# A change to a kernel

A Trainium2 kernel in raw Bass. Each change is traced through the code before it is run; then its result is given, and at the end why.

## The inputs

From the reference program:

~~~python
D_MODEL = 1024
BATCH = 1
SEQ = 256
DEPTH = 2
DEC_BATCH = 8
DEC_SEQ = 1
PAST_LEN = 256
PAGE_SIZE = 128
N_A_LAYERS = DEPTH // 2
N_B_LAYERS = DEPTH - N_A_LAYERS
N_DENSE = (DEPTH + 1) // 2
N_MOE = DEPTH // 2
GLA_HEADS = 4
GLA_KEY_DIM = D_MODEL // 2
GLA_VAL_DIM = D_MODEL
GLA_DK = GLA_KEY_DIM // GLA_HEADS
GLA_DV = GLA_VAL_DIM // GLA_HEADS
GLA_GATE_RANK = 16
GLA_GATE_NORM = 16.0
GLA_CHUNK = 64
GLA_IN_DIM = 2 * GLA_KEY_DIM + 2 * GLA_VAL_DIM + GLA_GATE_RANK
SB_HEADS = 16
SB_HEAD_DIM = D_MODEL // SB_HEADS
SB_QBLOCK = 128
SB_BIAS_INIT = -7.0
D_FF = 2816
N_EXPERTS = 8
TOP_K = 2
D_FF_EXPERT = 3584
EPS = 1e-6
kernel_name = "yoco_gla_stickbreaking_adaln_decoder_step"
~~~

The reference program's inputs, by name, type and shape:

~~~text
x_prompt: float32 [1, 256, 1024]
x_sample: float32 [8, 1, 1024]
cache_k: float32 [20, 128, 16, 64]
cache_v: float32 [20, 128, 16, 64]
state_gla: float32 [1, 8, 4, 128, 256]
page_table: int32 [8, 2]
c_prompt: float32 [1, 1024]
c_sample: float32 [8, 1024]
ada_w: float32 [2, 1024, 6144]
ada_b: float32 [2, 6144]
norm_mix: float32 [2, 1024]
norm_ffn: float32 [2, 1024]
gla_w_in: float32 [1, 1024, 3088]
gla_w_gate2: float32 [1, 16, 512]
gla_b_gate: float32 [1, 512]
gla_norm: float32 [1, 256]
gla_w_out: float32 [1, 1024, 1024]
kv_norm: float32 [1024]
kv_ada_w: float32 [1024, 2048]
kv_ada_b: float32 [2048]
kv_w: float32 [1024, 2048]
sb_w_q: float32 [1, 1024, 1024]
sb_b: float32 [1, 16]
sb_w_out: float32 [1, 1024, 1024]
ffn_w_gate_up: float32 [1, 1024, 5632]
ffn_w_down: float32 [1, 2816, 1024]
moe_w_router: float32 [1, 1024, 8]
moe_b_router: float32 [1, 8]
moe_w_gate_up: float32 [1, 8, 1024, 7168]
moe_w_down: float32 [1, 8, 3584, 1024]
final_norm: float32 [1024]
final_ada_w: float32 [1024, 2048]
final_ada_b: float32 [2048]
~~~

## The kernel

This version passes the check below. Parts that the changes do not touch are left out, as marked.

~~~python
from contextlib import ExitStack
import concourse.bass as bass
from concourse import mybir
ALU = mybir.AluOpType
ACT = mybir.ActivationFunctionType
AX = mybir.AxisListType
F32 = mybir.dt.float32
F32R = mybir.dt.float32r
U32 = mybir.dt.uint32
I32 = mybir.dt.int32
P = 128
D = 1024
KC = D // P
TP = 256
NB = 8
T = TP + NB
TT = 3
TOK = [P, P, NB]
NC9 = 1 + NB
# ... lines 20 to 22 left out
NCH = TP // C
HALF = C // 2
# ... lines 25 to 30 left out
EPS = 1e-6
EXP_CAP = 43.0
S0 = 4
RING = 3
UNITS = 4
QUART = 1024
AHEAD = UNITS - 1
CAP = 128
TURN_ROWS_AT, SPLIT_ROWS_AT, GATE_ROWS_AT = 66, 70, 40
# ... lines 40 to 46 stand in the diff
SHIFT = {MIX0: 0, FFN0: 24, KV: 96, MIX1: 48, FFN1: 72, FINAL: 112}
SCALE = {MIX0: 8, FFN0: 32, KV: 104, MIX1: 56, FFN1: 80, FINAL: 120}
GAIN = {MIX0: 0, FFN0: 16, KV: 32, MIX1: 8, FFN1: 24, FINAL: 40}
GATE = {MIX0: 16, FFN0: 40, MIX1: 64, FFN1: 88}
GLA_GAIN, GLA_BIAS, VEC_B = 48, 50, 54
ADA_ORDER = [*range(16), *range(24, 28), *range(16, 24), *range(28, 32)]
ADA_GROUPS = ((0, (0, 1)), (4, (2, 3)), (16, (4, 5)), (18, (4, 5)), (20, (6, 7)), (22, (6, 7)), (28, (2, 3)))
BEHIND_SUMS = {FFN0: 16, MIX1: 18, KV: 20}
ADA_STARTS = [start for start, _ in ADA_GROUPS]
ADA_BANKS = [[banks for start, banks in ADA_GROUPS if start <= i][-1][i % 2] for i in range(len(ADA_ORDER))]
ADA_NEEDED = {MIX0: 4, FFN0: 12, MIX1: 16, KV: 20, FFN1: 26, FINAL: 32}
# ... lines 58 to 94 left out
def build(nc, A, O, cap=CAP):
    y_prompt, y_sample, k_prompt, v_prompt, gla_prompt, k_sample, v_sample, gla_sample = O
    ctx = ExitStack()
    with ctx:
# ... lines 99 to 107 left out
        mod = sb("mod", [P, P, NC9])
        gain = sb("gain", [P, 6, KC, NC9])
        vec_a = sb("vec_a", [P, P])
        vec_b = sb("vec_b", [P, VEC_B])
        rstd = sb("rstd", [P, T])
# ... lines 113 to 119 left out
        ones = sb("ones", [P, P])
        neg_after = sb("neg_after", [P, P])
        before = sb("before", [P, P])
# ... lines 123 to 130 left out
        psum = ctx.enter_context(nc.psum_tensor("psum", [P, 8 * 512], F32))
        pb = [psum[:, i * 512:(i + 1) * 512] for i in range(8)]
        stages = ctx.enter_context(ExitStack())
        def st_sb(stage, name, shape, dt=F32):
            return stage.enter_context(nc.sbuf_tensor(name, shape, dt))
        hh = st_sb(stages, "hh", [P, KC, T], F32R)
        hl = st_sb(stages, "hl", [P, KC, T], F32R)
        stage = ExitStack()
        big = st_sb(stage, "big", [P, 24, T])
# ... lines 140 to 151 left out
        crow, at = piece(0, [NC9, D])
        csilu, at = piece(at, [NC9, D])
# ... lines 154 to 157 left out
        ke, _ = piece(at, [P, GH, TP])
# ... lines 159 to 165 left out
        qe, at = piece(at, [P, GH, TP])
# ... lines 167 to 177 left out
        k_rows, at = piece(at, [P, NB, DK])
        restart, _ = piece(at, [P, TP])
        rows_kv, at = piece(at, [P, 3 * P])
        ss_o, at = piece(at, [P, 2 * GH + 1])
        assert at <= WORK, at
        o_s, _ = piece(at - (2 * GH + 1) - 3 * P - NB * DK, [P, DV])
        flat = lambda v: v.rearrange("p a b -> p (a b)")
# ... lines 185 to 190 stand in the diff
        act_lo = st_sb(stage, "act_lo", [P, FFC, T], F32R)
        silu_a = st_sb(stage, "silu_a", [P, 2, T])
        act32 = st_sb(stage, "act32", [P, 2, T])
        zero_rows = st_sb(stage, "zero_rows", [P, D])
        stage.close()
        stage = ExitStack()
        kvq = st_sb(stage, "kvq", [P, 24, T])
# ... lines 198 to 209 left out
        rows_s = pb[4][:, TP:TP + KC * NB].rearrange("p (k b) -> p k b", b=NB)
# ... lines 211 to 267 left out
        def sel(b):
            return ident[0:NB, b:b + 1].to_broadcast([NB, P])
        S = {}
# ... lines 271 to 273 left out
        named("consts", "c_zero", "small_loaded", "c_loaded", "x_loaded", "vec_turned", "vec_kept",
              "c_silu", "c_turned", "c_kept",
              "x_turned", "x_kept", "hi_ready", "lo_ready", "unit_used", "ada_done", "ada_copied", "ada_turned",
              "ada_kept", "gains_ready", "squared", "ss_done", "ms_ready", "root_ready", "scaled", "h_ready", "hs_ready",
              "hh_ready", "hsh_ready", "hsl_ready", "hl_ready", "kept_act", "kept_dve", "silu_done", "act_step", "dve_step",
# ... lines 279 to 366 left out
        def _(eng):
            eng.dma_start(crow[0:1, :], A["c_prompt"]).then_inc(S["c_loaded"], 16)
            eng.dma_start(crow[1:NC9, :], A["c_sample"]).then_inc(S["c_loaded"], 16)
# ... lines 370 to 432 left out
        def _(eng):
            eng.memset(ones[:], 1.0).then_inc(S["consts"], 1)
# ... lines 435 to 493 left out
            eng.wait_ge(S["hl_ready"], (IN_FFN + 1) * KC)
# ... lines 495 to 500 left out
            eng.tensor_scalar(sixty_fourth[:], ones[:], 1.0 / 64, None, ALU.mult).then_inc(S["att_consts"], 1)
# ... lines 502 to 513 left out
            eng.wait_ge(S["hl_ready"], (IN_KV + 1) * KC)
# ... lines 515 to 582 left out
        def _(eng):
            eng.wait_ge(S["consts"], 11 + STRIPS)
            eng.wait_ge(S["c_silu"], 1)
            for k in range(KC):
                last = eng.transpose(pb[5][:, k * 16:k * 16 + NC9], csilu[:, k * P:(k + 1) * P], ident[0:NC9, 0:NC9])
            last.then_inc(S["c_turned"], 1)
            eng.wait_ge(S["x_loaded"], 16 * TT)
            for k in range(KC):
                if k >= 2:
                    eng.wait_ge(S["x_kept"], k - 1)
# ... lines 593 to 603 left out
            def ada(lo, hi, ends=False):
                for u in range(lo, hi):
                    i, j = u // 4, u % 4
                    if j == 0 and i >= 1 and i in ADA_STARTS:
                        eng.wait_ge(S["ada_kept"], i)
                    elif j == 0 and i >= 2:
                        eng.wait_ge(S["ada_kept"], i - 1)
                    if j == 1:
                        landed(eng, "ada", i)
                    if j % 2 == 1:
                        for g in range(STRIPS):
                            k = (j // 2) * STRIPS + g
                            last = eng.matmul(pb[ADA_BANKS[i]][g * STRIP:(g + 1) * STRIP, :], c_pad[:, k, :],
                                              cols8(slot("ada", i))[:, k, :], start=j == 1, stop=j == 3)
                            if j == 3:
                                last.then_inc(S["ada_done"], 1)
                    if j == 1 and i not in ADA_STARTS:
                        ada_turn(i - 1)
                if ends:
                    ada_turn(hi // 4 - 1)
            eng.wait_ge(S["c_kept"], 1)
            ada(0, 4)
# ... lines 626 to 637 stand in the diff
                    eng.wait_ge(S[who], value)
            def three(to, wh, wl, ah, al, start, stop):
                eng.matmul(to, wh, ah, start=start, stop=False)
                eng.matmul(to, wh, al, start=False, stop=False)
                return eng.matmul(to, wl, ah, start=False, stop=stop)
            def project(kind, n_tiles, m, first=0, then=None):
                for i in range(first, n_tiles):
                    for j in range(4):
# ... lines 646 to 649 left out
                        for k in range(KC):
                            if i == 0 and j == 0:
                                if k == 0 and m in SHORT_IN:
                                    eng.wait_ge(S["hsl_ready"], SHORT_IN.index(m) + 1)
                                eng.wait_ge(S["hl_ready"], m * KC + k + 1)
                            last = three(pb[n % 4][:, 0:T], wh[:, k, :], wl[:, k, :], hh[:, k, :], hl[:, k, :],
                                         k == 0, k == KC - 1)
                        last.then_inc(S["unit_used"], 1)
                        if then:
                            then(4 * i + j)
# ... lines 660 to 668 stand in the diff
            eng.wait_ge(S["r_kept"], 1)
            for g in range(GH):
                last = eng.matmul(pb[4 + g][:, 0:T], w_gate2[:, g * DK:(g + 1) * DK], rT[:], start=True, stop=True)
            last.then_inc(S["gate_done"], 1)
            def turn_v(t):
                eng.wait_ge(S["kept_act"], 16)
                eng.wait_ge(S["decayed"], 6)
                if t == 1:
                    eng.wait_ge(S["v_kept"], 1)
                for j in range(8):
                    eng.transpose(pb[4 + j // 4][:, (j % 4) * P:(j % 4 + 1) * P], big[:, 8 + j, t * P:(t + 1) * P], ident[:])
# ... lines 680 to 694 left out
            def turn_kv_s():
                eng.wait_ge(S["scores_kept"], 1)
                for g in range(GH):
                    to = pb[7][g * STRIP:(g + 1) * STRIP, :]
                    eng.matmul(to[:, 0:P], big[:, GH + g, T - STRIP:T], ident[:], start=True, stop=True)
                    for a in range(2):
                        last = eng.matmul(to[:, (a + 1) * P:(a + 2) * P], big[:, 8 + 2 * g + a, T - STRIP:T], ident[:], start=True, stop=True)
# ... lines 702 to 758 left out
            project("gla_in", 6, IN_GLA, first=1, then=lambda i: i in AFTER_IN and AFTER_IN[i][0](*AFTER_IN[i][1:]))
# ... lines 760 to 782 left out
            eng.wait_ge(S["ada_kept"], 16)
# ... lines 784 to 817 left out
            eng.wait_ge(S["ada_kept"], 20)
# ... lines 819 to 822 left out
            def behind_kv(i):
                if i == 0:
                    ada_turn(21)
                if i in TURN_AFTER:
                    if TURN_AFTER[i] == 0:
                        eng.wait_ge(S["ada_kept"], 22)
# ... lines 829 to 857 left out
            def values(g):
                eng.wait_ge(S["p_exp"], g + 1)
                eng.wait_ge(S["hl_ready"], IN_SB_OUT * KC + g)
# ... lines 861 to 882 left out
            def own_rows(i, done):
                eng.wait_ge(S["own_ready"], i + 1)
                eng.wait_ge(S["hl_ready"], IN_SB_OUT * KC + done)
# ... lines 886 to 932 left out
            eng.wait_ge(S["hs_ready"], FFN1 + 1)
            for k in range(KC):
                eng.wait_ge(S["h_ready"], LONG_NO[FFN1] * KC + k + 1)
# ... lines 936 to 1009 left out
            with eng.Else():
                eng.wait_ge(S["ada_kept"], 32)
# ... lines 1012 to 1017 left out
                for n, row in enumerate((mod[:, GATE[FFN1]:GATE[FFN1] + KC, 0], gain[:, FINAL, :, 0],
                                         mod[:, SHIFT[FINAL]:SHIFT[FINAL] + KC, 0])):
# ... lines 1020 to 1079 left out
                eng.matmul(pb[7][:, 0:NB], ones[:], squares_s[:], start=True, stop=True).then_inc(S["sum_s"], 1)
                eng.wait_ge(S["hs_final"], 1)
                for k in range(KC):
                    last = eng.transpose(pb[5 + k // 4][0:NB, k % 4 * P:(k % 4 + 1) * P], h[:, k, TP:T], ident[:])
                last.then_inc(S["hs_turned"], 1)
        @block.scalar
        def _(eng):
            steps = [0]
            def link(ins):
                steps[0] += 1
                ins.then_inc(S["act_step"], 1)
                eng.wait_ge(S["act_step"], steps[0])
            def split(m, late=False):
# ... lines 1093 to 1100 left out
                eng.copy(unit(w_hi, kind, m, ks), quarter(slot(kind, i), kind, m % 4, ks)).then_inc(S["hi_ready"], 1)
# ... lines 1102 to 1108 left out
            eng.copy(c_pad[:, :, 0:NC9], pb[5][:, 0:P].rearrange("p (k c) -> p k c", c=16)[:, :, 0:NC9]).then_inc(S["c_kept"], 1)
            def ada_copy(i):
                eng.wait_ge(S["ada_done"], STRIPS * (i + 1))
                if i >= 2:
                    eng.wait_ge(S["ada_turned"], i - 1)
                eng.copy(ada_row[:, i % 2, :], pb[ADA_BANKS[i]]).then_inc(S["ada_copied"], 1)
            def first_splits(kind):
                for m in range(AHEAD):
                    split(UNIT_AT[kind, 0] + m, late=True)
            def ada(lo, hi, ends=False):
                for u in range(lo, hi):
                    i, j = u // 4, u % 4
                    if j == 0 and i not in ADA_STARTS:
# ... lines 1122 to 1128 stand in the diff
                    eng.preload_act_table_set("sqrt_and_others")
                for k in range(KC if m in ROOT_NO else 0):
                    if after:
                        eng.wait_ge(after[0], after[1] - KC + k + 1)
                    eng.activation(h[:, k, :], x[:, k, :], ACT.Square).then_inc(S["squared"], 1)
                ada(*during or (0, 0))
                eng.wait_ge(S["gains_ready"], m + 1)
                if m in ROOT_NO:
                    eng.wait_ge(S["ms_ready"], ROOT_NO[m] + 1)
                    eng.activation(rstd[:], rstd[:], ACT.Sqrt).then_inc(S["root_ready"], 1)
                else:
                    eng.wait_ge(S["unit_used"], UNIT_AT["sb_q", 1] + 4)
                if m in SHORT:
                    eng.wait_ge(S["hs_ready"], m + 1)
                    eng.copy(hh[:, :, TP:T], h[:, :, TP:T]).then_inc(S["hsh_ready"], 1)
                    for k in range(KC):
                        eng.wait_ge(S["scaled"], m * KC + k + 1)
                        eng.activation(hh[:, k, 0:TP], h[:, k, 0:TP], ACT.Identity,
                                       bias=mod[:, SHIFT[m] + k, 0:1]).then_inc(S["hh_ready"], 1)
                        if k == 3:
                            ada_copy(BEHIND_SUMS[m])
                    ada_copy(BEHIND_SUMS[m] + 1)
                    return
                for k in range(KC + 1):
                    if k < KC:
                        eng.wait_ge(S["scaled"], m * KC + k + 1)
                        eng.activation(h[:, k, 0:TP], h[:, k, 0:TP], ACT.Identity, bias=mod[:, SHIFT[m] + k, 0:1],
                                       scale=gain[:, m, k, 0:1]).then_inc(S["h_ready"], 1)
                    if splits and k >= 1:
                        eng.wait_ge(S["h_ready"], LONG_NO[m] * KC + k)
                        if k == 1:
                            eng.wait_ge(S["hs_ready"], m + 1)
                        eng.copy(hh[:, k - 1, :], h[:, k - 1, :]).then_inc(S["hh_ready"], 1)
            def block(kind, i):
                u = UNIT_AT[kind, i // 4] + i % 4
                split(u + AHEAD)
                eng.wait_ge(S["unit_used"], u + 1)
                return pb[BLOCK_AT[kind, i] % 4][:, 0:T]
# ... lines 1167 to 1175 stand in the diff
                eng.preload_act_table_set("natural_log_exp_and_others")
                eng.wait_ge(S["gate_done"], 1)
                for g in range(GH):
                    eng.activation(la[:, g, :], pb[4 + g][:, 0:T], ACT.Identity, bias=vec_b[:, GLA_BIAS + g:GLA_BIAS + g + 1])
                    last = eng.activation(t_abs[:, g, :], pb[4 + g][:, 0:T], ACT.Abs,
                                          bias=vec_b[:, GLA_BIAS + g:GLA_BIAS + g + 1])
                link(last)
                link(eng.activation(t_abs, t_abs, ACT.Exp, scale=-1.0))
                eng.activation(t_abs, t_abs, ACT.Ln, bias=1.0).then_inc(S["log_sig"], 1)
            ends = cum.rearrange("p (u s) t -> p u s t", s=2)[:, :, 1, HALF - 1]
            factors = ((qd, qd), (kd, kd), (qo, qo), (ko, ko),
                       (qe, cum.rearrange("p u t -> p (u t)").rearrange("p (h t) -> p h t", h=GH)),
                       (ke, ke), (dec, ends), (ea[:], la[:, :, TP:T]))
            def keep_v(t):
                eng.wait_ge(S["v_turned"], t + 1)
                eng.copy(vtok[:, t, 0:512], pb[4])
                eng.copy(vtok[:, t, 512:D], pb[5])
                eng.copy(ktok[:, t, :], pb[6]).then_inc(S["v_kept"], 1)
            for i in range(24):
                if i == 4:
                    log_sigmoid()
                if 11 <= i < 19:
                    if i == 11:
                        eng.wait_ge(S["args_ready"], 1)
                    eng.activation(*factors[i - 11], ACT.Exp, scale=1.0 / 16.0).then_inc(S["exps_ready"], 1)
                got = block("gla_in", i)
                if i < 4:
                    ins = eng.activation(big[:, i, :], got, ACT.Copy, scale=float(DK) ** -0.5)
                else:
                    ins = eng.copy(big[:, i, :], got)
# ... lines 1206 to 1208 left out
                if i == 22:
                    eng.wait_ge(S["kvs_turned"], 1)
                    eng.copy(rows_kv, pb[7][:, 0:3 * P]).then_inc(S["kvs_kept"], 1)
            def scale_o(t):
                eng.wait_ge(S["o_done"], t + 1)
                got = [pb[4 + 2 * t + g // 2][:, (g % 2) * DV:(g % 2 + 1) * DV] for g in range(GH)]
                for g in range(GH):
                    last = eng.activation(o_tok[:, t, g * DV:(g + 1) * DV], got[g], ACT.Square, accum_out=ss_o[:, t * GH + g:t * GH + g + 1])
                link(last)
                root = ss_o[:, t * GH:(t + 1) * GH]
                eng.activation(root, root, ACT.Sqrt, bias=tiny[:], scale=1.0 / DV).then_inc(S["o_root"], 1)
                eng.wait_ge(S["o_rstd"], t + 1)
                for g in range(GH):
                    last = eng.activation(o_tok[:, t, g * DV:(g + 1) * DV], got[g], ACT.Copy, scale=ss_o[:, t * GH + g:t * GH + g + 1])
                last.then_inc(S["o_scaled"], 1)
            ada(16, 28)
            eng.preload_act_table_set("sqrt_and_others")
# ... lines 1226 to 1228 left out
            eng.activation(big[:, 16:24, :], big[:, 16:24, :], ACT.Silu).then_inc(S["out_gates"], 1)
            eng.preload_act_table_set("sqrt_and_others")
            by_half = lambda v, t: v[:, :, t * P:(t + 1) * P]
            for b in range(NB):
                ada(32 + 4 * b, 36 + 4 * b)
                if b in (4, 6):
                    t = b // 6
                    eng.wait_ge(S["o_gated"], 2 * t + 2)
                    eng.copy(by_half(hh, t), by_half(h, t)).then_inc(S["o_hi"], 1)
            ada_copy(15)
            eng.wait_ge(S["os_done"], STRIPS * NB)
            root = ss_o[:, 2 * GH:2 * GH + 1]
            link(eng.activation(o_s, pb[4][:, 0:DV], ACT.Square, accum_out=root))
            eng.activation(root, root, ACT.Sqrt, bias=tiny[:], scale=1.0 / DV).then_inc(S["o_root"], 1)
            eng.wait_ge(S["o_rstd"], 3)
            eng.activation(o_s, pb[4][:, 0:DV], ACT.Copy, scale=root).then_inc(S["os_scaled"], 1)
            eng.wait_ge(S["o_gated"], 6)
            eng.copy(hh[:, :, TP:T], h[:, :, TP:T]).then_inc(S["hh_ready"], KC)
            first_splits("gla_out")
            split_during("gla_out", 2)
            norm(FFN0, after=(S["kept_dve"], empt[BLOCK_AT["gla_out", 7]][1]))
# ... lines 1250 to 1252 left out
            for i in range(FFC + 1):
# ... lines 1254 to 1259 left out
                if i >= 1:
                    eng.wait_ge(S["kept_dve"], empt[BLOCK_AT["ffn_up", 2 * i - 2]][1])
                    eng.copy(act_hi[:, i - 1, :], act32[:, (i - 1) % 2, :]).then_inc(S["act_hi_ready"], 1)
            split_during("ffn_down", 6)
            norm(MIX1, after=(S["kept_dve"], empt[BLOCK_AT["ffn_down", 7]][1]))
            eng.wait_ge(S["att_consts"], 4 + 2 * STRIPS)
            for i in range(8):
                eng.activation(kvq[:, 16 + i, :], block("sb_q", i), ACT.Copy, scale=float(SD) ** -0.5).then_inc(S["kept_act"], 1)
            norm(KV)
            eng.wait_ge(S["qs_turned"], 1)
            eng.copy(qs_tok[:, 0:512], pb[4][0:NB, :])
            eng.copy(qs_tok[:, 512:D], pb[5][0:NB, :]).then_inc(S["qs_kept"], 1)
            def keep_kv(i):
                t, q = TURNS[i]
                eng.wait_ge(S["kv_turned"], i + 1)
                eng.copy(kvtok[0:TOK[t], t, q * 512:(q + 1) * 512], pb[6 + i % 2][0:TOK[t], :]).then_inc(S["kv_kept"], 1)
            for i in range(16):
                eng.copy(kvq[:, i, :], block("kv", i)).then_inc(S["kept_act"], 1)
# ... lines 1278 to 1283 left out
            def soft(g):
# ... lines 1285 to 1290 left out
                eng.activation(lg, lg, ACT.Ln, bias=1.0).then_inc(S["soft_ready"], 1)
# ... lines 1292 to 1294 left out
            for g in range(G + 1):
# ... lines 1296 to 1300 left out
                if g >= 1:
                    eng.wait_ge(S["pv_done"], g)
                    eng.copy(hh[:, g - 1, 0:TP], pb[4][:, 0:TP]).then_inc(S["hh_ready"], 1)
                if g in ADA_DURING:
                    ada(4 * ADA_DURING[g], 4 * ADA_DURING[g] + 4, ends=g == G - 1)
                if g == 1:
                    eng.wait_ge(S["abs_s"], 1)
                    link(eng.activation(ls, ls, ACT.Exp, scale=-1.0))
                    eng.activation(ls, ls, ACT.Ln, bias=1.0).then_inc(S["soft_s"], 1)
# ... lines 1310 to 1315 left out
            eng.copy(hh[:, :, TP:T], rows_s).then_inc(S["os_hi"], 1)
# ... lines 1317 to 1320 left out
            eng.copy(lg8[:], pb[4][0:NE, 0:T]).then_inc(S["lg_kept"], 1)
            eng.preload_act_table_set("natural_log_exp_and_others")
            for i in range(2 * TT):
                t, a = i // 2, i % 2
                eng.wait_ge(S["h_tok_turned"], i + 1)
                eng.copy(h_tok[0:TOK[t], t, a * 512:(a + 1) * 512], pb[6 + i % 2][0:TOK[t], :]).then_inc(S["h_tok_kept"], 1)
# ... lines 1327 to 1331 left out
            with eng.If(busiest > cap):
                eng.wait_ge(S["gateT_done"], 1)
                eng.copy(gateT[:], pb[4][0:NE, 0:T]).then_inc(S["gateT_kept"], 1)
                for e in range(NE):
                    eng.wait_ge(S["gbc_done"], e + 1)
                    eng.copy(gate_bc[:, e, :], pb[6 + e % 2][:, 0:T]).then_inc(S["gbc_kept"], 1)
# ... lines 1338 to 1342 left out
                norm(FINAL, splits=False)
                for i in range(6):
                    t, a = i // 2, i % 2
                    eng.wait_ge(S["y_turned"], i + 1)
                    eng.copy(ytok[0:TOK[t], t, a * 512:(a + 1) * 512], pb[4 + i % 2][0:TOK[t], :]).then_inc(S["y_kept"], 1)
            with eng.Else():
                for i in range(4):
                    eng.wait_ge(S["once_turned"], i + 1)
                    eng.copy(x_tok[:, i // 2, i % 2 * 512:(i % 2 + 1) * 512], pb[i]).then_inc(S["once_kept"], 1)
                eng.wait_ge(S["once_turned"], 5)
                eng.copy(last_kept, pb[4][0:KC, 0:3 * P]).then_inc(S["once_kept"], 1)
# ... lines 1354 to 1356 left out
                def keep_gathered(done):
                    for a in range(2):
                        eng.wait_ge(S["xe_turned"], done + (a + 1))
                        eng.copy(xe_hi[:, 4 * a:4 * a + 4, :],
                                 pb[7 - 3 * a].rearrange("p (k c) -> p k c", k=4)).then_inc(S["xe_hi_ready"], 1)
                eng.preload_act_table_set("silu_and_others")
                keep_gathered(0)
                with eng.Fori(0, NE) as it:
                    for j in range(4 * PER_E):
# ... lines 1366 to 1370 left out
                        eng.copy(unit(w_hi, kind, n), quarter(ring[(BASE + j // 4) % RING], kind, j % 4)).then_inc(S["hi_ready"], 1)
                        if j == UNITS - 1:
                            eng.wait_ge(S["y_kept_free"], it + 1)
                            eng.copy(y_e[:], psum[:, 5 * 512:7 * 512]).then_inc(S["y_e_kept"], 1)
# ... lines 1375 to 1379 left out
                        if j % 8 == 7 and 15 <= j <= 63:
                            p = (j - 15) // 8
                            eng.wait_ge(S["turned"], it * 7 + (p + 1))
                            eng.copy(at_hi[:, 4 * p:4 * p + 4, :], pb[4 if p % 2 == 0 else 7]
# ... lines 1384 to 1386 left out
                eng.preload_act_table_set("sqrt_and_others")
                eng.wait_ge(S["unit_used"], NE * (4 * PER_E) + NU)
                eng.wait_ge(S["y_kept_free"], NE + 1)
                eng.copy(y_e[:], psum[:, 5 * 512:7 * 512]).then_inc(S["y_e_kept"], 1)
                def root_of(t):
                    eng.wait_ge(S["x_final"], t + 1)
                    link(eng.activation(back[t][:, 0, :], x_tok[:, t, :], ACT.Square, accum_out=square_sum[:, t:t + 1]))
                    eng.activation(square_sum[:, t:t + 1], square_sum[:, t:t + 1], ACT.Sqrt, bias=tiny[:],
                                   scale=1.0 / D).then_inc(S["root_final"], 1)
# ... lines 1396 to 1401 left out
                eng.activation(squares_s[:], pb[7][:, 0:NB], ACT.Sqrt, bias=tiny[:], scale=1.0 / D).then_inc(S["root_s"], 1)
                put_out(0)
                eng.wait_ge(S["hs_turned"], 1)
                link(eng.copy(y_e[0:NB, :], psum[0:NB, 5 * 512:7 * 512]))
# ... lines 1406 to 1408 left out
        def _(eng):
            steps = [0]
            def link(ins):
                steps[0] += 1
                ins.then_inc(S["dve_step"], 1)
                eng.wait_ge(S["dve_step"], steps[0])
            def split(m, late=False):
# ... lines 1416 to 1420 left out
                eng.tensor_tensor(unit(w_lo, kind, m, ks), quarter(slot(kind, i), kind, m % 4, ks),
                                  unit(w_hi, kind, m, ks), ALU.subtract).then_inc(S["lo_ready"], 1)
# ... lines 1423 to 1426 left out
            for k in range(KC):
                eng.wait_ge(S["x_turned"], k + 1)
                eng.tensor_copy(x[:, k, :], pb[6 + k % 2][:, 0:T]).then_inc(S["x_kept"], 1)
            def ada_add(i):
                o = ADA_ORDER[i]
                eng.wait_ge(S["ada_turned"], i + 1)
                to, got = mod[:, 4 * o:4 * o + 4, :], pb[ADA_BANKS[i]].rearrange("p (k g c) -> p k c g", k=4, c=STRIP)
                link(eng.tensor_reduce(to, got[:, :, 0:NC9, :], AX.X, ALU.add))
                eng.tensor_tensor(to, to, vec_a[:, 4 * o:4 * o + 4].unsqueeze(2).to_broadcast([P, 4, NC9]),
                                  ALU.add).then_inc(S["ada_kept"], 1)
            def ada(lo, hi, ends=False):
                for u in range(lo, hi):
                    i, j = u // 4, u % 4
                    if j == 3 and i not in ADA_STARTS:
                        ada_add(i - 1)
                if ends:
                    ada_add(hi // 4 - 1)
            ada(0, 4)
            eng.wait_ge(S["vec_turned"], 1)
# ... lines 1446 to 1452 stand in the diff
                eng.scalar_tensor_tensor(gain[:, m, :, :], mod[:, SCALE[m]:SCALE[m] + KC, :], 1.0,
                                         vec_b[:, GAIN[m]:GAIN[m] + KC].unsqueeze(2).to_broadcast([P, KC, NC9]),
                                         ALU.add, ALU.mult).then_inc(S["gains_ready"], 1)
                eng.wait_ge(S["gains_ready"], m + 1)
                if m in ROOT_NO:
                    eng.wait_ge(S["ss_done"], ROOT_NO[m] + 1)
                    eng.tensor_scalar(rstd[:], pb[7][:, 0:T], 1.0 / D, EPS, ALU.mult, ALU.add).then_inc(S["ms_ready"], 1)
                    eng.wait_ge(S["root_ready"], ROOT_NO[m] + 1)
                    link(eng.reciprocal(rstd[:], rstd[:]))
                else:
                    eng.wait_ge(S["unit_used"], UNIT_AT["sb_q", 1] + 4)
                hs = h[:, :, TP:T]
                link(eng.tensor_tensor(hs, x[:, :, TP:T], rstd[:, TP:T].unsqueeze(1).to_broadcast([P, KC, NB]), ALU.mult))
                link(eng.tensor_tensor(hs, hs, gain[:, m, :, 1:NC9], ALU.mult))
                eng.tensor_tensor(hs, hs, mod[:, SHIFT[m]:SHIFT[m] + KC, 1:NC9], ALU.add).then_inc(S["hs_ready"], 1)
                if m in SHORT:
                    for k in range(KC + 1):
                        if k < KC:
                            eng.scalar_tensor_tensor(h[:, k, 0:TP], x[:, k, 0:TP], gain[:, m, k, 0:1], rstd[:, 0:TP],
                                                     ALU.mult, ALU.mult).then_inc(S["scaled"], 1)
                        if k == 0:
                            eng.wait_ge(S["hsh_ready"], SHORT.index(m) + 1)
                            eng.wait_ge(S["hs_ready"], m + 1)
                            eng.tensor_tensor(hl[:, :, TP:T], hs, hh[:, :, TP:T], ALU.subtract).then_inc(S["hsl_ready"], 1)
                            continue
                        done = IN_OF[m] * KC + k
                        eng.wait_ge(S["hh_ready"], done)
                        eng.scalar_tensor_tensor(hl[:, k - 1, 0:TP], h[:, k - 1, 0:TP], mod[:, SHIFT[m] + k - 1, 0:1],
                                                 hh[:, k - 1, 0:TP], ALU.add, ALU.subtract).then_inc(S["hl_ready"], 1)
# ... lines 1482 to 1491 stand in the diff
            def add_to_x(got, k, gate, parted, value):
                xs, ts = x[:, k, TP:T], tmp8[:, k, :]
                eng.scalar_tensor_tensor(x[:, k, 0:TP], got[:, 0:TP], mod[:, gate + k, 0:1], x[:, k, 0:TP], ALU.mult, ALU.add)
                eng.tensor_tensor(ts, got[:, TP:T], mod[:, gate + k, 1:NC9], ALU.mult).then_inc(parted, 1)
                eng.wait_ge(parted, value)
                return eng.tensor_tensor(xs, xs, ts, ALU.add)
            def add_block(kind, i, gate):
                n = BLOCK_AT[kind, i]
                tile = i // 4 * DOWN_ROWS + DOWN_ROWS - 1 if kind == "ffn_down" else i // 4
                u = UNIT_AT[kind, tile] + i % 4
                split(u + AHEAD)
                eng.wait_ge(S["unit_used"], u + 1)
                if empt[n][1] > 1:
# ... lines 1505 to 1512 stand in the diff
            u_in = UNIT_AT["gla_in", 2] + AHEAD
            split(u_in)
            eng.wait_ge(S["consts"], 11 + STRIPS)
            cums = cum.rearrange("p u t -> p (u t)").rearrange("p (h t) -> p h t", h=GH)
            for g in range(GH):
                last = eng.tensor_tensor_scan(cums[:, g, :], restart, la[:, g, 0:TP], 0.0, ALU.mult, ALU.add)
            link(last)
            split(u_in + 1)
            mid = cum[:, :, HALF // 2 - 1:HALF // 2].to_broadcast([P, 32, HALF])
            link(eng.tensor_tensor(qd, cum, mid, ALU.subtract))
            eng.tensor_scalar(kd, qd, -1.0, 16.0 * EXP_CAP, ALU.mult, ALU.min)
            halves = cum.rearrange("p (u s) t -> p u s t", s=2)
            seam = halves[:, :, 0, HALF - 1:HALF].to_broadcast([P, 16, HALF])
            eng.tensor_tensor(qo, halves[:, :, 1, :], seam, ALU.subtract)
            link(eng.tensor_tensor(ko, seam, halves[:, :, 0, :], ALU.subtract))
            split(u_in + 2)
            chunks = cum.rearrange("p (u s) t -> p u (s t)", s=2)
            eng.tensor_tensor(ke.rearrange("p h t -> p (h t)").rearrange("p (u t) -> p u t", u=16),
                              chunks[:, :, C - 1:C].to_broadcast([P, 16, C]), chunks, ALU.subtract)
# ... lines 1532 to 1535 left out
            q, k = big[:, 0:GH, 0:TP], big[:, GH:2 * GH, 0:TP]
# ... lines 1537 to 1551 left out
            eng.tensor_copy(q_pad[:, :, 0:NB * STRIP:STRIP + 1], big[:, 0:GH, TP:T]).then_inc(S["q_pad_ready"], 1)
            eng.wait_ge(S["scores_done"], 1)
            got = pb[7].rearrange("p (u t) -> p u t", t=C)
            eng.tensor_tensor(st[:, :, HALF:C], got[:, :, HALF:C], upto[:, HALF:C].unsqueeze(1).to_broadcast([P, 8, HALF]), ALU.mult)
            for lo in (0, C):
                last = eng.tensor_tensor(st[lo:lo + HALF, :, 0:HALF], got[lo:lo + HALF, :, 0:HALF],
                                         upto[lo:lo + HALF, 0:HALF].unsqueeze(1).to_broadcast([HALF, 8, HALF]), ALU.mult)
            last.then_inc(S["scores_kept"], 1)
            eng.wait_ge(S["kvs_kept"], 1)
            eng.tensor_tensor(k_rows, rows_kv[:, 0:P].unsqueeze(1).to_broadcast([P, NB, DK]),
                              of_sample[:].unsqueeze(2).to_broadcast([P, NB, DK]), ALU.mult).then_inc(S["k_rows_ready"], 1)
            def next_state(c):
# ... lines 1564 to 1570 left out
                for g in range(GH):
                    last = eng.scalar_tensor_tensor(state[c][:, g, :], state[c - 1][:, g, :], dec[:, g * NCH + c:g * NCH + c + 1],
                                                    u[:, g, :], ALU.mult, ALU.add)
                last.then_inc(S["state_ready"], 1)
            def update_s(b):
# ... lines 1576 to 1578 left out
                for g in range(GH):
                    last = eng.scalar_tensor_tensor(s[:, g, :], s[:, g, :], ea[:, g, b:b + 1], pb[g % 2][:, g // 2 * DV:(g // 2 + 1) * DV],
                                                    ALU.mult, ALU.add)
                last.then_inc(S["s_updated"], 1)
            def gate_o(t):
                eng.wait_ge(S["o_turned"], t + 1)
                eng.wait_ge(S["out_gates"], 1)
                for a in range(2):
                    of = lambda v: v.rearrange("p (g a) t -> p g a t", a=2)[:, :, a, t * P:(t + 1) * P]
                    eng.scalar_tensor_tensor(of(h[:]), pb[6 + a].rearrange("p (g t) -> p g t", g=GH),
                                             vec_b[:, GLA_GAIN + a:GLA_GAIN + a + 1], of(big[:, 16:24, :]),
                                             ALU.mult, ALU.mult).then_inc(S["o_gated"], 1)
            def low_o(t):
                eng.wait_ge(S["o_hi"], t + 1)
                by_half = lambda v: v[:, :, t * P:(t + 1) * P]
                eng.tensor_tensor(by_half(hl), by_half(h), by_half(hh), ALU.subtract)
            def roots(n, lo, hi):
                eng.wait_ge(S["o_root"], n + 1)
                eng.reciprocal(ss_o[:, lo:hi], ss_o[:, lo:hi]).then_inc(S["o_rstd"], 1)
# ... lines 1598 to 1625 left out
            eng.wait_ge(S["hh_ready"], (IN_GLA_OUT + 1) * KC)
            eng.tensor_tensor(hl[:, :, TP:T], h[:, :, TP:T], hh[:, :, TP:T], ALU.subtract).then_inc(S["hl_ready"], KC)
# ... lines 1628 to 1635 left out
            for i in range(FFC + 1):
# ... lines 1637 to 1647 left out
                if i >= 1:
                    eng.wait_ge(S["act_hi_ready"], i)
                    eng.tensor_tensor(act_lo[:, i - 1, :], act32[:, (i - 1) % 2, :], act_hi[:, i - 1, :],
                                      ALU.subtract).then_inc(S["act_ready"], 1)
# ... lines 1652 to 1661 left out
            eng.tensor_tensor(bias_r[SD:P, :], sb_bias[SD:P, :], bias_r[SD:P, :], ALU.subtract).then_inc(S["bias_ready"], 1)
# ... lines 1663 to 1676 left out
            def page1_scores(b):
                eng.wait_ge(S["prod1_ready"], b + 1)
                eng.tensor_reduce(zs[:, 1, b, 0:SH], by_head(page_of(b, 1)), AX.X, ALU.add).then_inc(S["z_s_ready"], 1)
# ... lines 1680 to 1690 left out
            def softplus(g):
                eng.wait_ge(S["soft_ready"], g + 1)
                lg = l_buf[:, g % 2, :, :]
                eng.scalar_tensor_tensor(lg, z_banks(g), 0.0, lg, ALU.max, ALU.add).then_inc(S["l_ready"], 1)
# ... lines 1695 to 1697 left out
            def own_values(i):
# ... lines 1699 to 1701 left out
                eng.tensor_tensor(own_v, pb[5].rearrange("p (h d) -> p h d", h=8),
                                  own.unsqueeze(2).to_broadcast([P, 8, SD]), ALU.mult).then_inc(S["own_ready"], 1)
            for g in range(G + 1):
                if g + 1 < G:
                    softplus(g + 1)
                if g >= 1:
                    eng.wait_ge(S["hh_ready"], IN_SB_OUT * KC + g)
                    eng.tensor_tensor(hl[:, g - 1, 0:TP], pb[4][:, 0:TP],
                                      hh[:, g - 1, 0:TP], ALU.subtract).then_inc(S["hl_ready"], 1)
# ... lines 1711 to 1717 left out
                if g == 1:
                    eng.wait_ge(S["soft_s"], 1)
                    eng.scalar_tensor_tensor(as_rows(ls), as_rows(z_of_s), 0.0, as_rows(ls), ALU.max, ALU.add).then_inc(S["l_s"], 1)
                if g == 2:
                    eng.wait_ge(S["rcs_done"], 1)
                    eng.tensor_tensor(as_rows(z_of_s), as_rows(z_of_s), pb[5][:, 0:256].rearrange("p (r h) -> p r h", h=SH),
                                      ALU.add).then_inc(S["args_s"], 1)
# ... lines 1725 to 1727 left out
            eng.tensor_tensor(hl[:, :, TP:T], rows_s, hh[:, :, TP:T], ALU.subtract).then_inc(S["os_lo"], 1)
# ... lines 1729 to 1744 left out
            eng.tensor_tensor(e2[:, 0:TT], top[:, :, 1], top[:, :, 0], ALU.subtract).then_inc(S["gates_exp"], 1)
# ... lines 1746 to 1753 left out
            eng.tensor_tensor(chosen[:], hit2[:], hit[:], ALU.add).then_inc(S["gates_ready"], 1)
# ... lines 1755 to 1807 left out
            with eng.Else():
# ... lines 1809 to 1811 left out
                eng.wait_ge(S["ada_kept"], ADA_NEEDED[FINAL])
                for c, w in enumerate((w1, w2)):
                    eng.tensor_scalar(gate_s[:, c, :], ident[0:NB, 0:NB], w[0:NB, 2:3], None, ALU.mult)
                eng.scalar_tensor_tensor(gain[:, FINAL, :, :], mod[:, SCALE[FINAL]:SCALE[FINAL] + KC, :], 1.0,
                                         vec_b[:, GAIN[FINAL]:GAIN[FINAL] + KC].unsqueeze(2).to_broadcast([P, KC, NC9]),
                                         ALU.add, ALU.mult).then_inc(S["last_gains"], 1)
                def keep_gathered(done):
                    for a in range(2):
                        eng.wait_ge(S["xe_hi_ready"], done + (a + 1))
                        eng.tensor_tensor(xe_lo[:, 4 * a:4 * a + 4, :], pb[7 - 3 * a].rearrange("p (k c) -> p k c", k=4),
                                          xe_hi[:, 4 * a:4 * a + 4, :], ALU.subtract).then_inc(S["xe_lo_ready"], 1)
# ... lines 1823 to 1825 left out
                with eng.Fori(0, NE) as it:
                    for j in range(4 * PER_E):
# ... lines 1828 to 1830 left out
                        eng.tensor_tensor(unit(w_lo, kind, n), quarter(ring[(BASE + j // 4) % RING], kind, j % 4),
                                          unit(w_hi, kind, n), ALU.subtract).then_inc(S["lo_ready"], 1)
# ... lines 1833 to 1839 left out
                        if j % 8 == 7 and 15 <= j <= 63:
                            p = (j - 15) // 8
                            eng.wait_ge(S["at_hi_ready"], it * 7 + (p + 1))
                            eng.tensor_tensor(at_lo[:, 4 * p:4 * p + 4, :],
                                              pb[4 if p % 2 == 0 else 7].rearrange("p (k c) -> p k c", k=4),
                                              at_hi[:, 4 * p:4 * p + 4, :], ALU.subtract).then_inc(S["at_lo_ready"], 1)
# ... lines 1846 to 1853 left out
                for t in range(2):
                    eng.wait_ge(S[f"y_back{t}"], 32)
                    link(eng.scalar_tensor_tensor(x_tok[:, t, :], back[t][:, 0, :], w1[:, t:t + 1], x_tok[:, t, :], ALU.mult, ALU.add))
                    eng.scalar_tensor_tensor(x_tok[:, t, :], back[t][:, 1, :], w2[:, t:t + 1], x_tok[:, t, :],
                                             ALU.mult, ALU.add).then_inc(S["x_final"], 1)
# ... lines 1859 to 1864 left out
                eng.tensor_reduce(squares_s[:], tmp8[:].rearrange("p k b -> p b k"), AX.X, ALU.add).then_inc(S["ss_s"], 1)
                def finish(t):
# ... lines 1867 to 1870 left out
                    eng.tensor_tensor(x_tok[:, t, :], x_tok[:, t, :], row_bc[:, 2, :], ALU.add).then_inc(S["y_final"], 1)
# ... lines 1872 to 1876 left out
                eng.tensor_tensor(hs, hs, mod[:, SHIFT[FINAL]:SHIFT[FINAL] + KC, 1:NC9], ALU.add).then_inc(S["hs_final"], 1)
# ... lines 1878 to 1895 left out
~~~

## The check

Each version is built for the chip and then run in the instruction-level simulator with its race detector on. The run must end, and the outputs must be finite and agree with the reference within bounds. A version can fail by a data race, a semaphore race, a deadlock, NaN or inf, wrong values, a read of memory that it has not written, or a refusal by the build. The simulator fills memory that was never written with NaN and refuses most reads of bytes that still belong to an earlier tile.

## Change 1, to the kernel above

~~~diff
--- before.py
+++ after.py
@@ -40,7 +40,7 @@
 TILE = 4096
 MIX0, FFN0, MIX1, KV, FFN1, FINAL = range(6)
 IN_GLA, IN_GLA_OUT, IN_FFN, IN_Q, IN_KV, IN_SB_OUT = range(6)
-IN_OF = {FFN0: IN_FFN, MIX1: IN_Q, KV: IN_KV}
+IN_OF = {MIX0: IN_GLA, FFN0: IN_FFN, MIX1: IN_Q, KV: IN_KV}
 SHORT, SHORT_IN = list(IN_OF), list(IN_OF.values())
 LONG_NO = {MIX0: 0, FFN1: 1, FINAL: 2}
 ROOT_NO = {MIX0: 0, FFN0: 1, MIX1: 2, FFN1: 3, FINAL: 4}
@@ -185,6 +185,7 @@
         state += [flat(big[:, 0:8, :])[:, i * GH * DV:(i + 1) * GH * DV].rearrange("p (g v) -> p g v", g=GH) for i in range(2)]
         o_tok = flat(big[:, 8:16, :])[:, 0:2 * D].rearrange("p (t d) -> p t d", t=2)
         vtok = flat(h[:])[:, 0:2 * D].rearrange("p (t d) -> p t d", t=2)
+        x_scaled = big[:, 2 * KC:3 * KC, :]
         xtok = big[:, :, :].rearrange("p a b -> p (a b)")[:, 0:TT * D].rearrange("p (t d) -> p t d", t=TT)
         stage = ExitStack()
         act_hi = st_sb(stage, "act_hi", [P, FFC, T], F32R)
@@ -626,12 +627,13 @@
             eng.wait_ge(S["small_loaded"], 16 * 14)
             eng.transpose(pb[4][:, 0:P], h[:, 0, 0:P], ident[:])
             eng.transpose(pb[4][:, P:P + VEC_B], h[0:VEC_B, 1, 0:P], ident[0:VEC_B, 0:VEC_B]).then_inc(S["vec_turned"], 1)
-            ada(4, 16, ends=True)
-            def sum_squares(m):
+            def sum_squares(m, squares=h):
                 for k in range(KC):
                     eng.wait_ge(S["squared"], ROOT_NO[m] * KC + k + 1)
-                    last = eng.matmul(pb[7][:, 0:T], ones[:], h[:, k, :], start=k == 0, stop=k == KC - 1)
+                    last = eng.matmul(pb[7][:, 0:T], ones[:], squares[:, k, :], start=k == 0, stop=k == KC - 1)
                 last.then_inc(S["ss_done"], 1)
+            sum_squares(MIX0, x_scaled)
+            ada(4, 16, ends=True)
             def free_bank(n):
                 if n >= 4:
                     who, value = empt[n - 4]
@@ -660,9 +662,9 @@
             def h_is_ready(m):
                 eng.wait_ge(S["h_ready"], LONG_NO[m] * KC + KC)
                 eng.wait_ge(S["hs_ready"], m + 1)
-            sum_squares(MIX0)
-            h_is_ready(MIX0)
+            eng.wait_ge(S["hs_ready"], MIX0 + 1)
             for k in range(KC):
+                eng.wait_ge(S["h_ready"], LONG_NO[MIX0] * KC + k + 1)
                 last = eng.matmul(pb[5][0:GR, 0:T], wr[:, k, :], h[:, k, :], start=k == 0, stop=k == KC - 1)
             last.then_inc(S["r_done"], 1)
             project("gla_in", 1, IN_GLA)
@@ -1122,7 +1124,22 @@
                         ada_copy(i - 1)
                 if ends:
                     ada_copy(hi // 4 - 1)
-            ada(0, 16, ends=True)
+            for k in range(KC):
+                eng.wait_ge(S["x_kept"], k + 1)
+                eng.activation(x_scaled[:, k, :], x[:, k, :], ACT.Square).then_inc(S["squared"], 1)
+            ada_copy(0)
+            eng.preload_act_table_set("sqrt_and_others")
+            eng.wait_ge(S["ms_ready"], ROOT_NO[MIX0] + 1)
+            eng.activation(rstd[:], rstd[:], ACT.Sqrt).then_inc(S["root_ready"], 1)
+            for i in range(1, 4):
+                ada_copy(i)
+            eng.wait_ge(S["hs_ready"], MIX0 + 1)
+            eng.copy(hh[:, :, TP:T], h[:, :, TP:T]).then_inc(S["hsh_ready"], 1)
+            eng.wait_ge(S["gains_ready"], MIX0 + 1)
+            for k in range(KC):
+                eng.wait_ge(S["scaled"], MIX0 * KC + k + 1)
+                eng.activation(hh[:, k, 0:TP], x_scaled[:, k, 0:TP], ACT.Identity, bias=mod[:, SHIFT[MIX0] + k, 0:1],
+                               scale=gain[:, MIX0, k, 0:1]).then_inc(S["hh_ready"], 1)
             first_splits("gla_in")
             def norm(m, splits=True, during=(), after=None):
                 if m in ROOT_NO:
@@ -1167,9 +1184,7 @@
             def split_during(kind, n_tiles, first=0):
                 for u in range(4 * first, 4 * n_tiles):
                     split(UNIT_AT[kind, 0] + u + AHEAD)
-            eng.wait_ge(S["x_kept"], KC)
             eng.wait_ge(S["vec_kept"], 2)
-            norm(MIX0)
             eng.wait_ge(S["r_done"], 1)
             eng.copy(rT, pb[5][0:GR, 0:T]).then_inc(S["r_kept"], 1)
             def log_sigmoid():
@@ -1446,7 +1461,38 @@
             eng.tensor_copy(vec_a[:], pb[4][:, 0:P]).then_inc(S["vec_kept"], 1)
             eng.tensor_copy(vec_b[:], pb[4][:, P:P + VEC_B]).then_inc(S["vec_kept"], 1)
             eng.wait_ge(S["vec_kept"], 2)
-            ada(4, 16, ends=True)
+            eng.wait_ge(S["ss_done"], ROOT_NO[MIX0] + 1)
+            eng.tensor_scalar(rstd[:], pb[7][:, 0:T], 1.0 / D, EPS, ALU.mult, ALU.add).then_inc(S["ms_ready"], 1)
+            eng.wait_ge(S["root_ready"], ROOT_NO[MIX0] + 1)
+            link(eng.reciprocal(rstd[:], rstd[:]))
+            ada_add(0)
+            hs_in = h[:, :, TP:T]
+            eng.tensor_tensor(hs_in, x[:, :, TP:T], rstd[:, TP:T].unsqueeze(1).to_broadcast([P, KC, NB]), ALU.mult)
+            for k in range(KC):
+                if k in (2, 6):
+                    ada_add(1 + k // 4)
+                eng.tensor_tensor(x_scaled[:, k, 0:TP], x[:, k, 0:TP], rstd[:, 0:TP], ALU.mult).then_inc(S["scaled"], 1)
+            ada_add(3)
+            eng.wait_ge(S["ada_kept"], ADA_NEEDED[MIX0])
+            eng.scalar_tensor_tensor(gain[:, MIX0, :, :], mod[:, SCALE[MIX0]:SCALE[MIX0] + KC, :], 1.0,
+                                     vec_b[:, GAIN[MIX0]:GAIN[MIX0] + KC].unsqueeze(2).to_broadcast([P, KC, NC9]),
+                                     ALU.add, ALU.mult).then_inc(S["gains_ready"], 1)
+            eng.wait_ge(S["gains_ready"], MIX0 + 1)
+            eng.wait_ge(S["scaled"], (MIX0 + 1) * KC)
+            link(eng.tensor_tensor(hs_in, hs_in, gain[:, MIX0, :, 1:NC9], ALU.mult))
+            eng.tensor_tensor(hs_in, hs_in, mod[:, SHIFT[MIX0]:SHIFT[MIX0] + KC, 1:NC9], ALU.add).then_inc(S["hs_ready"], 1)
+            for k in range(KC + 1):
+                if k < KC:
+                    eng.tensor_scalar(h[:, k, 0:TP], x_scaled[:, k, 0:TP], gain[:, MIX0, k, 0:1], mod[:, SHIFT[MIX0] + k, 0:1],
+                                      ALU.mult, ALU.add).then_inc(S["h_ready"], 1)
+                if k == 0:
+                    eng.wait_ge(S["hsh_ready"], SHORT.index(MIX0) + 1)
+                    eng.wait_ge(S["hs_ready"], MIX0 + 1)
+                    eng.tensor_tensor(hl[:, :, TP:T], hs_in, hh[:, :, TP:T], ALU.subtract).then_inc(S["hsl_ready"], 1)
+                    continue
+                eng.wait_ge(S["h_ready"], LONG_NO[MIX0] * KC + k)
+                eng.wait_ge(S["hh_ready"], IN_GLA * KC + k)
+                eng.tensor_tensor(hl[:, k - 1, 0:TP], h[:, k - 1, 0:TP], hh[:, k - 1, 0:TP], ALU.subtract).then_inc(S["hl_ready"], 1)
             first_splits("gla_in")
             def norm(m):
                 eng.wait_ge(S["ada_kept"], ADA_NEEDED[m])
@@ -1482,10 +1528,6 @@
                     return
                 for k in range(KC):
                     eng.tensor_tensor(h[:, k, 0:TP], x[:, k, 0:TP], rstd[:, 0:TP], ALU.mult).then_inc(S["scaled"], 1)
-            def low_parts(m):
-                for k in range(KC):
-                    eng.wait_ge(S["hh_ready"], m * KC + k + 1)
-                    eng.tensor_tensor(hl[:, k, :], h[:, k, :], hh[:, k, :], ALU.subtract).then_inc(S["hl_ready"], 1)
             def split_during(kind, n_tiles, first=0):
                 for u in range(4 * first, 4 * n_tiles):
                     split(UNIT_AT[kind, 0] + u + AHEAD)
@@ -1505,8 +1547,6 @@
                     eng.wait_ge(S["kept_dve"], empt[n][1] - 1)
                 steps[0] += 1
                 add_to_x(pb[n % 4], i % 8, gate, S["dve_step"], steps[0]).then_inc(S["kept_dve"], 1)
-            norm(MIX0)
-            low_parts(IN_GLA)
             split_during("gla_in", 2)
             eng.wait_ge(S["log_sig"], 1)
             link(eng.scalar_tensor_tensor(la, la, 0.0, t_abs, ALU.min, ALU.subtract))
~~~

### Trace

1. The diff, in order.
 - `IN_OF` gains MIX0, so `SHORT` = [MIX0, FFN0, MIX1, KV] and the `hsh_ready`/`hsl_ready` indices shift by one.
 - `x_scaled` = `big[:, 16:24, :]`, a new name over existing bytes.
 - PE: `sum_squares(MIX0, x_scaled)` moves ahead of `ada(4, 16)` and writes `pb[7]`. The r matmuls wait on `h_ready` per k.
 - ACT: `ada(0, 16)` becomes eight Squares, copy 0, the Sqrt, copies 1 to 3, and the `hh` writes. `wait_ge(S["x_kept"], KC)` and `norm(MIX0)` go.
 - DVE: `rstd`, the ada adds, scaling, gains, `hs`, `h` and `hl` are written inline. `low_parts` and `norm(MIX0)` go.

2. Bytes of `x_scaled`. It starts at element 16*264 = 4224 of `big`. `xtok` covers 3*1024 = 3072 elements, so it ends earlier. ACT writes the squares, PE reads them, and DVE overwrites them with scaled values only after `wait_ge(S["ss_done"], 1)`. All eight matmuls precede that increment, and each waited for its Square. The overwrite is ordered. The placement of the `piece` buffers is among omitted lines, so it gives no finding.

3. Do the vector rows in `h` survive? They lie in `h[:, 0, 0:P]` and `h[0:VEC_B, 1, 0:P]`. The squares no longer touch `h`, and DVE's first new write to `h` follows `vec_kept` 2, which follows `vec_turned`. They survive.

4. Is there a cycle between the engines? PE finishes `ada(0, 4)`, giving `ada_done` = STRIPS, then does the sums. ACT does eight Squares, `ada_copy(0)`, then waits `ms_ready` 1. DVE gives it after `ss_done`, ACT gives `root_ready`, and DVE takes `ada_add(0)`, needing `ada_turned` 1. PE turns 0 inside i=1, with `ada_copied` 1 already present. At i=2 PE waits `ada_kept` 1, which DVE gives, and turn 1 needs ACT copy 1, which follows the Sqrt. At i=3 PE waits `ada_kept` 2, which DVE gives at k=2. Copy 3 needs `ada_turned` 2, and add 3 needs turn 3 from `ends=True`. Every link moves forward.

5. Tail of the norm. `gains_ready` reaches 1 after `ada_kept` 4. The four groups give mod rows 0..15, covering SHIFT 0..7 and SCALE 8..15. DVE gives `hs_ready` 1, ACT then copies the sample columns and gives `hsh_ready` 1, and DVE waits `SHORT.index(MIX0) + 1` = 1. For k=1 DVE waits `h_ready` 1 and `hh_ready` 1, for k=8 it waits 8 and 8. `hl_ready` ends at 8, the value `project` needs for IN_GLA with m*KC+k+1. FFN0 now waits `hsh_ready` 2, which is its second increment. PE waits `hsl_ready` 1 for IN_GLA. Counts agree.

6. DVE read after write. The first `hs_in` product has no link. The next use follows `wait_ge(S["scaled"], 8)`, eight later instructions of the same strictly FIFO engine, so it is finished. The `h[:, k, 0:TP]` writes read `x_scaled` after the same wait. The `hl` reads wait `h_ready` k. The sample-column update waits `hs_ready`. The Trainium skill names a semaphore as a cure for such pairs, and each has one.

7. Values. ACT forms gain*x_scaled+shift into `hh`; DVE forms the same sum in fp32 into `h` and subtracts. The split remains consistent, and small rounding differences are absorbed by `hl`. On the later write of `big[:, 16:24]`: these blocks come after `project` has waited for all `hl_ready`, so the readers of `x_scaled` are done.

8. Bank `pb[7]` at its new time. The x turns use `pb[6 + k % 2]`, so k = 1, 3, 5, 7 use bank 7, and DVE evacuates with `eng.tensor_copy(x[:, k, :], pb[6 + k % 2][:, 0:T]).then_inc(S["x_kept"], 1)`. PE's guard in that loop is `wait_ge(S["x_kept"], k - 1)`. At its last trip k=7 it waits for 6, so copies 0..5 are complete. Copies 6 and 7 may be pending, and copy 7 reads bank 7.

9. What holds back the first sum matmul, which has start=True on `pb[7][:, 0:T]`? PE waits `c_kept`, a DMA landing in `ada(0, 4)`, `small_loaded`, then `squared` >= 1. The ACT Square for k=0 waits only `x_kept` 1. `c_kept` is an ACT copy of `pb[5]`. None of these implies `x_kept` 8. The `vec_turned` increment is made by PE and waits for nobody on DVE.

10. Was it closed before? Yes: ACT waited `x_kept` KC before any Square, and PE ran `ada(4, 16, ends=True)` with `ada_kept` waits that follow all DVE copies. Both went with this change. The wait for `squared` 8 comes only at matmul k=7, after the k=0 matmul has already overwritten the bank.

11. Could DVE still be reading? If DVE is delayed at copy 6, ACT can already have squared k=0 and PE can issue matmul 0. Copy 7 then reads sums instead of turned x, or meets a PE write in the same bank and quadrants. The Trainium skill's PSUM page asks for a semaphore guard by bank between TensorE and VectorE. The DMA for the first ada weights makes the overlap unlikely in time but does not order the pair. Lines 593 to 603 are omitted and could hold a wait; the printed lines contain none.

12. Weighing. The protocol, counts and arithmetic of the new norm close. One pair stays open: DVE's copy of `x[:, 7, :]` from `pb[7]` against PE's first square-sum matmul into `pb[7]`. A detector that goes by semaphore order should report it before any value is compared. The forecast is a data race, with some doubt because of the omitted PE lines and the favourable timing.

Verdict before the run: it fails with a data race (chance of passing: 38 in 100).

### Result

The version failed with a data race.

~~~text
PsumBankConflict: PSUM bank conflict (core 0): PE WRITE(psum) and the earlier DVE READ(psum) both use PSUM bank 7, partitions 0-31, and nothing orders them: the earlier instruction is DVE instruction #9 and engine PE is only synchronized with DVE instructions through #7.
Prior Instruction I-9427 : DVE TensorCopy wait:S[x_turned]>=8 out=[dt.float32@x_set+1848:[[2112, 128], [1, 264]]] in=[dt.float32@psum_set+3584:[[4096, 128], [1, 264]]]  update:S[x_kept]++1
Current Instruction I-1079 :  PE Matmult wait:S[squared]>=1 out=[dt.float32@psum_set+3584:[[4096, 128], [1, 264]]] in=[dt.float32@big_set+4224:[[6336, 128], [1, 264]], dt.float32@ones_set:[[128, 128], [1, 128]]] start_tensor_calc=True stop_tensor_calc=False tile_size=(128, 128) tile_position=(0, 0) 
~~~

## Trying a fix

Steps 8 to 11 found it: I-9427, DVE #9, waits `x_turned` 8, so it copies `x[:, 7, :]` from bank 7; PE's last `x_kept` wait, 6, fits #7. I-1079, the first sum matmul, waits only `squared` 1. PE must wait for `x_kept` KC before it.

~~~diff
--- before.py
+++ after.py
@@ -633,4 +633,5 @@
                     last = eng.matmul(pb[7][:, 0:T], ones[:], squares[:, k, :], start=k == 0, stop=k == KC - 1)
                 last.then_inc(S["ss_done"], 1)
+            eng.wait_ge(S["x_kept"], KC)
             sum_squares(MIX0, x_scaled)
             ada(4, 16, ends=True)
~~~

`x_kept` reaches 8 only when DVE's last copy has read bank 7, so the first sum matmul now follows that read. No cycle arises: those copies need only `x_turned`, which PE has already given, and the wait changes no count. The early sums, the move to `x_scaled` and the new norm stay. The remaining risk is a second fault hidden by this early stop, chiefly among the left-out lines; the printed counts of the new norm agree. Chance of passing: 87 in 100.

The patched version passed the check.

The run confirms the forecast: with PE waiting for all eight `x_kept` increments the check passes, though the patched version was not run on a chip. The patch cures the fault. It gives up only the start of the first sum matmul while DVE's last copies are pending; the early sums and the new norm stay. Making ACT wait for `x_kept` KC before its Squares would order the pair too.

## Why change 1 failed

The deciding rule comes from the message and the Trainium skill's PSUM page: two engines on one bank and quadrant need semaphore waits that order them, directly or through another engine. If the two overlap, a chip raises `PSUM_COLLISION` and colliding reads mostly return wrong data. If the matmul comes first, the copy takes sums for x. How often either would happen was not measured.

Before the change, ACT's `eng.wait_ge(S["x_kept"], KC)` and PE's `ada(4, 16, ends=True)` each stood ahead of the sums.

The trace in hindsight. The forecast was right, and for the reported cause. Steps 8 and 9 decided it and hold, and step 10 named two lost protections correctly. The message also confirms step 2's start of `x_scaled`, element 4224. Steps 11 and 12 left open whether the omitted PE lines held a wait; the message settles that none of them ordered this pair. Step 4 rested on the unprinted body of `ada_turn`. Its words that `ada_copied` 1 is already present at turn 0 are not proved: PE's sums wait only for the Squares, and copy 0 follows those on ACT. No cycle comes of it, since copy 0 waits only for the `ada_done` count that PE gives before the sums. The patched version, which differs only by the added wait, passed, so the check found no other fault in what steps 2 to 7 accepted.

To carry over. When work that uses a PSUM bank is moved ahead of another phase, recount what the remaining waits, direct or through other engines, prove about the other engines' earlier accesses to that bank. By itself, a guard of `k - 1` inside a two-bank loop leaves the last two evacuations unproven.
